# A change to a kernel

A Trainium2 kernel in raw Bass. Each change is traced through the code before it is run; then its result is given, and at the end why.

## The inputs

From the reference program:

~~~python
D_MODEL = 1024
BATCH = 1
SEQ = 128
DEPTH = 4
DEC_BATCH = 1
DEC_SEQ = 512
PAST_LEN = 128
GRID_W = 64
N_MIXERS = 3
N_FNET_LAYERS = (DEPTH + 2) // N_MIXERS
N_POOL_LAYERS = (DEPTH + 1) // N_MIXERS
N_MLA_LAYERS = DEPTH // N_MIXERS
N_FOURIER_GROUPS = 4
FOURIER_GROUP = D_MODEL // N_FOURIER_GROUPS
POOL_WINDOWS = (2, 4, 8, 16)
N_POOL_GROUPS = len(POOL_WINDOWS)
POOL_GROUP = D_MODEL // N_POOL_GROUPS
N_HEADS = 8
QK_NOPE = 128
QK_ROPE = 64
V_HEAD = 128
Q_RANK = 768
KV_RANK = 512
ROPE_AXIS = QK_ROPE // 2
ROPE_BASE = 10000.0
Q_BLOCK = 128
SM_SCALE = (QK_NOPE + QK_ROPE) ** -0.5
D_FF = 2816
CONV_W = 3
N_MOD = 6
EPS = 1e-6
kernel_name = 'hybrid_fnet_pool_mla_diffusion_step'
_drawn_inputs = setup_inputs
def setup_inputs(seed: int = 0) -> dict:
    key = jax.random.key(seed)
    ks = jax.random.split(key, 24)
    def nrm(k, shape, scale):
        return jax.random.normal(k, shape, jnp.float32) * scale
    D = D_MODEL
    return {
        'x_prompt': nrm(ks[0], (BATCH, SEQ, D), 1.0),
        'x_sample': nrm(ks[1], (DEC_BATCH, DEC_SEQ, D), 1.0),
        'cache_ckv': nrm(ks[2], (DEC_BATCH, N_MLA_LAYERS, PAST_LEN, KV_RANK), 1.0),
        'cache_kpe': nrm(ks[3], (DEC_BATCH, N_MLA_LAYERS, PAST_LEN, QK_ROPE), 1.0),
        'c': nrm(ks[4], (DEC_BATCH, D), 1.0),
        'c_ctx': nrm(ks[5], (D,), 1.0),
        'w_ada': nrm(ks[6], (DEPTH, D, N_MOD * D), D ** -0.5),
        'b_ada': nrm(ks[7], (DEPTH, N_MOD * D), 0.02),
        'w_fnet': nrm(ks[8], (N_FNET_LAYERS, D, D), D ** -0.5),
        'w_pool': nrm(ks[9], (N_POOL_LAYERS, N_POOL_GROUPS, POOL_GROUP, POOL_GROUP), POOL_GROUP ** -0.5),
        'pool_scale': 1.0 + nrm(ks[10], (N_POOL_LAYERS, D), 0.1),
        'w_dq': nrm(ks[11], (N_MLA_LAYERS, D, Q_RANK), D ** -0.5),
        'g_q': 1.0 + nrm(ks[12], (N_MLA_LAYERS, Q_RANK), 0.1),
        'w_uq': nrm(ks[13], (N_MLA_LAYERS, Q_RANK, N_HEADS * (QK_NOPE + QK_ROPE)), Q_RANK ** -0.5),
        'w_dkv': nrm(ks[14], (N_MLA_LAYERS, D, KV_RANK + QK_ROPE), D ** -0.5),
        'g_kv': 1.0 + nrm(ks[15], (N_MLA_LAYERS, KV_RANK), 0.1),
        'w_ukv': nrm(ks[16], (N_MLA_LAYERS, KV_RANK, N_HEADS * (QK_NOPE + V_HEAD)), KV_RANK ** -0.5),
        'w_o': nrm(ks[17], (N_MLA_LAYERS, N_HEADS * V_HEAD, D), (N_HEADS * V_HEAD) ** -0.5),
        'w_ffn_in': nrm(ks[18], (DEPTH, D, 2 * D_FF), D ** -0.5),
        'w_ffn_conv': nrm(ks[19], (DEPTH, CONV_W, 2 * D_FF), CONV_W ** -0.5),
        'b_ffn_conv': nrm(ks[20], (DEPTH, 2 * D_FF), 0.02),
        'w_ffn_out': nrm(ks[21], (DEPTH, D_FF, D), D_FF ** -0.5),
        'g_final': 1.0 + nrm(ks[22], (D,), 0.1),
    }
def setup_inputs(seed=0):
    import zlib
    import numpy as np
    out = dict(_drawn_inputs(seed))
    spreads = {}
    factors = {'cache_ckv': 4.129, 'cache_kpe': 7.408, 'g_q': 8.0, 'b_ffn_conv': 2.903}
    for name, (base, spread) in spreads.items():
        noise = np.random.default_rng([zlib.crc32(name.encode()), seed]).standard_normal(out[name].shape)
        drawn = base * np.exp(spread * noise) if base else spread * noise
        out[name] = __import__('jax').numpy.asarray(drawn.astype(out[name].dtype))
    for name, factor in factors.items():
        out[name] = (out[name] * factor).astype(out[name].dtype)
    return out
~~~

## The kernel

This version passes the check below. Parts that the changes do not touch are left out, as marked.

~~~python
from contextlib import ExitStack
import concourse.bass as bass
import numpy as np
from concourse import mybir
P = 128
D = 1024
KC = D // P
CTX, LAT, PAST = 128, 512, 128
GAP = 2
LAT0 = CTX + GAP
LAT1 = LAT0 + LAT
W = LAT1 + GAP
HALF = W // 2
# ... lines 14 to 34 left out
PADW = 8 + CTX + 8 + LAT + 8
# ... lines 36 to 40 left out
SEQ_COS, SEQ_SIN = LAT // 2 + 2, LAT // 2
# ... lines 42 to 46 left out
HEAD_SIZES = [RC * P, QC * P, QC * P, RC * 2 * VH, RC * P, QC * P]
T_RESULTS = [[10, 12, 14, 18, 20], [22, 24, 26, 28, 30]]
O_RESULTS = [[11, 13, 15, 19, 21], [23, 25, 27, 29, 31]]
K_RESULTS, QPE_RESULT, Q_RESULTS, ROTATION = [0, 16], 1, [2, 17], 3
# ... lines 51 to 57 stand in the diff
PIECES = [[(0, slice(0, CTX)), (1, slice(LAT0, HALF))], [(1, slice(HALF, LAT1))]]
FFN_TAIL = [list(range(KC)), list(range(KC))]
MLA_TAIL = [[2, 3, 4, 5, 6, 7], [7, 2, 3, 4, 5, 6]]
STEPS = {KC: {1: (0,), 2: (1, 2), 3: (3, 4), 4: (5,), 5: (6,), 6: (7, 8)}, 6: {1: (0, 1), 2: (2, 3, 4), 3: (5, 6), 4: (7,), 5: (8,)}}
# ... lines 62 to 70 left out
WEIGHT_PLACES = {4: [0, 1, 2, 3, 6, 7, 10, 11, 12, 13], 8: [0, 1, 4, 5, 8, 9, 12, 13, 16, 17]}
EXTRA_PLACES = {4: [4, 5, 8, 9], 8: [2, 3, 6, 7, 10, 11, 14, 15]}
EXTRA_TURNS = {4: (0, 1, 1, 0, 1, 1, 0, 0), 8: (1, 1, 1, 1, 1, 1, 1, 1)}
T_ORDER = (1, 2, 3, 4, 0)
# ... lines 75 to 80 stand in the diff
    units = [("token", 1), ("table", 0), ("table", 1), ("token", 2), ("token", 3), ("table", 2), ("token", 4),
             ("token", 0)]
    units += pe(SC1, SC1 + 1) + dve(SH1) + pe(SC1 + 2, SC1 + 3) + dve(SH1 + 1)
    for j in range(4):
# ... lines 85 to 104 left out
class Counts:
    def __init__(self):
# ... lines 107 to 112 left out
        self.stat = 0
# ... lines 114 to 122 left out
def build_backbone(nc, a):
# ... lines 124 to 129 left out
    with ExitStack() as ctx:
        sem = lambda name: ctx.enter_context(nc.semaphore(name))
        pb = lambda name, shape: ctx.enter_context(nc.psum_tensor(name, shape, f32))
        at = [(nc.sbuf_base + 31) // 32 * 32]
        def place(name, shape, dt=f32, offset=None):
            size = 4 * int(np.prod(shape[1:]))
            where = at[0] if offset is None else offset
            if offset is None:
                at[0] += size
            assert where + size <= nc.sbuf_usable_end, name
            return nc.alloc_sbuf_tensor_at(name, shape, dt, offset=where, align_bytes=4)
# ... lines 141 to 149 left out
        rows = place("rows", [P, 7, W])
        nyquist_raw = place("nyquist_raw", [P, UNIT], f32, rows_at)
        first_products = [place(f"first_products{z}", [P, UNIT], f32, rows_at + 12 * W + 4 * UNIT * z) for z in range(2)]
# ... lines 153 to 159 stand in the diff
        g_final = gains[:, QC + RC:QC + RC + KC]
        pool_scale = gains[:, QC + RC + KC:QC + RC + 2 * KC]
        edges = gains[:, QC + RC + 2 * KC:]
# ... lines 163 to 216 left out
        SUM, SQ, RSTD = 0, 1, 2
        XN = (3, 4, 5, 6)
        row = lambda i: rows[:, i, :]
        tab_cos, tab_sin = row(5), row(6)
        sum_q, rstd_q = row(3), row(4)
        probs = [row(3), row(4)]
        q_raw, q_rot = row(0), row(1)
        acc = [pb("acc0", [P, 2, 512]), pb("acc1", [P, 2, 512])]
        sacc = [pb("sacc0", [P, 2, 512]), pb("sacc1", [P, 2, 512])]
        halves = lambda t: t[:, :, 0:HALF]
# ... lines 227 to 261 left out
        rooted = sem("rooted")
# ... lines 263 to 268 left out
        setup_done = sem("setup_done")
# ... lines 270 to 301 left out
        def strip(i, size=512):
            return acc[i // 2 % 2][:, i % 2, 0:size]
# ... lines 304 to 307 left out
        def token_bank(c):
            return (acc[0], acc[1], sacc[0])[c % 3]
        def spectrum_pieces(c):
            bank = token_bank(c)
            return [(slice(first, last), bank[:, part, first - EVEN_COLS * part:last - EVEN_COLS * part], z)
# ... lines 313 to 321 left out
        def transposed_pieces(dst, src, tiles):
            flat = lambda z0, z1: dst[:, z0:z1, :].rearrange("p a b -> p (a b)")
# ... lines 324 to 326 left out
        def head_out(dst, i, h2, hh, q0):
            return dst[:, ds(4 * i + 2 * h2 + hh, 1), q0:q0 + P].rearrange("p o t -> p (o t)")
# ... lines 329 to 347 left out
        def half_bank(i):
            return acc[i // 2 % 2][:, i % 2, :]
# ... lines 350 to 352 left out
        def latent_bank(i):
            return (acc[0], acc[1], sacc[1])[i % 3]
        @block.sync
        def _(sp):
# ... lines 357 to 364 left out
        def _(pool):
# ... lines 366 to 375 left out
            def pooling():
                def scale_x(c):
                    nc.gpsimd.tensor_tensor(row(XN[c % 4]), x[:, c, :], row(RSTD), ALU.mult).then_inc(xn_ready, 1)
# ... lines 379 to 384 left out
                pool.wait_ge(rstd_done, n.stat + 2)
# ... lines 386 to 408 left out
            def ffn(layer):
                n.chunk += 2 * KC
                n.stat += 2
                for part, (_, count) in enumerate(PARTS):
# ... lines 413 to 451 left out
            for layer, kind in enumerate(MIXERS):
# ... lines 453 to 479 left out
                n.stat += {"mla": 4, "fnet": 2 * (layer > 0), "pool": 2}[kind]
                ffn(layer)
        @block.tensor
        def _(pe):
# ... lines 484 to 490 left out
            def token_halves(hi, lo):
                return [[t[:, 0:HALF], t[:, HALF:W]] for t in (hi, lo)]
            def acc_halves(p, size=HALF):
                return [acc[p][:, b, 0:size] for b in range(2)]
            def weights(slot, k, width=P):
# ... lines 496 to 509 stand in the diff
                pe.wait_ge(summed, n.squared)
                for b in range(2):
                    statistics_half(b)
# ... lines 513 to 529 left out
            def project(source, kn, ready, ready_from, more=0):
                def turn(i):
# ... lines 532 to 537 left out
                    def tile(j, k):
                        return product(acc_halves(j % 2), weights(j, k),
                                       token_halves(source[0][:, k, :], source[1][:, k, :]), k == 0, k == kn - 1)
# ... lines 541 to 554 left out
            def project_last(source, kn, ready=None, ready_from=0):
# ... lines 556 to 561 left out
                def tile(j, k):
                    return product(acc_halves(j), lhs(j, k), token_halves(source[0][:, k, :], source[1][:, k, :]),
# ... lines 564 to 571 left out
                def half_tile(i, j, b, ks):
                    for k in ks:
                        done = product([half_bank(i)[:, 0:HALF]], lhs(j, k), [[s_[:, k, SPANS[b]]] for s_ in source],
# ... lines 575 to 598 left out
            def first_tiles(outs, lhs, units, skewed):
                lags = (0, 2, 5)[:len(outs)]
                def chunk(j, k, b):
                    return product([outs[j][:, b, 0:HALF]], lhs(j, k), [[h[:, k, SPANS[b]]] for h in (h_hi, h_lo)],
                                   k == 0, k == KC - 1)
                for b in range(2):
                    for k in range(KC + lags[-1]):
                        for j, lag in enumerate(lags):
# ... lines 607 to 610 left out
                            if k == lag and b == 0:
                                wait_unit(units[j])
                                pe.wait_ge(result_taken, n.result - ((3, 1, 0)[j] if skewed else 0))
# ... lines 614 to 617 left out
                                done.then_inc(result_ready, 1)
                        if skewed and b == 0 and k == 3:
                            second_statistics()
                n.chunk += 2 * KC
# ... lines 622 to 630 stand in the diff
                lhs = lambda j, k: [w[:, k * P:(k + 1) * P] for w in ahead[j]]
                for part, (_, count) in enumerate(PARTS):
                    turn = 1 if ada_in_ffn(layer) else 2
                    def gate_or_value(i, j):
# ... lines 635 to 640 left out
                    if part == 0:
                        first_tiles([acc[0], acc[1], sacc[1]], lhs, first[:3], skewed)
                        wait_unit(first[3])
                        pe.wait_ge(rooted, n.stat)
                        for k in range(KC):
                            done = product([sacc[0][:, b, 0:HALF] for b in range(2)], lhs(3, k),
# ... lines 647 to 659 left out
            def modulation(unit, bank, column):
                u = first_place("pe", unit)
                pe.wait_ge(raw_ready[u % SLOTS], 16 * (u // SLOTS + 1))
                for k in range(KC):
                    done = nc.tensor.matmul(sacc[1][:, bank, WIDE * column:WIDE * (column + 1)],
# ... lines 665 to 667 left out
            def first_fnet():
                def token_tile(c, t):
                    bank, odd_at = token_bank(c), SEQ_SIN
                    lhs = [x_[:, t, c * P:(c + 1) * P] for x_ in (token_hi, token_lo)]
                    if t:
                        for odd, size in enumerate((SEQ_COS, SEQ_SIN)):
                            product([bank[:, odd, 0:size]], lhs, [[seq_table(p, t - 1, odd)] for p in range(2)],
                                    t == T_ORDER[0], t == LAT // P)
                    else:
                        product([bank[:, 0, SEQ_COS:EVEN_COLS]], lhs, [[ctx_table(p, 0)] for p in range(2)])
                        product([bank[:, 1, SEQ_SIN:ODD_COLS]], lhs, [[ctx_table(p, 1)] for p in range(2)]
# ... lines 679 to 730 left out
            def fold_project(layer, folds, following):
                base = n.result
                for m in range(KC):
# ... lines 734 to 739 left out
                    for part, tiles in enumerate(((0, 1, 2, 3, GROUPS), range(GROUPS + 1, FOLDED))):
                        for z, j in enumerate(tiles):
# ... lines 742 to 744 left out
                            done = product([acc[m % 2][:, part, 0:size]], lhs,
# ... lines 746 to 802 left out
            def rotate(source, out):
                for b in range(2):
                    done = nc.tensor.matmul(out[:, b, 0:HALF], perm[:], source[:, b * HALF:(b + 1) * HALF],
# ... lines 806 to 812 left out
            def latents():
                h_of = lambda k: token_halves(h_hi[:, k, :], h_lo[:, k, :])
                bank_halves = lambda i: [latent_bank(i)[:, b, 0:HALF] for b in range(2)]
                r, u = n.result, n.unit
                first_tiles(acc, lambda j, k: weights(j, k), [u, u + 1], True)
# ... lines 818 to 826 left out
                for m in range(QC):
# ... lines 828 to 830 left out
                    if m == 0:
                        pe.wait_ge(result_taken, r - 1)
                        rotate(kpe_raw, latent_bank(r - n.result))
                        r += 1
# ... lines 835 to 842 stand in the diff
                with pe.Fori(0, 2) as i:
                    for h2 in range(2):
                        r = n.result + 64 * i + 32 * h2
                        s = n.score + 20 * i + 10 * h2
# ... lines 847 to 851 left out
                        def project_unit(index, j, size, half, source, ready=None, ready_from=0):
                            pe.wait_ge(unit_done[slot(j)], use(j))
                            p = accumulator(index)
                            for k in range(size):
                                if ready is not None:
                                    pe.wait_ge(ready, ready_from + k + 1)
                                done = product(acc_halves(p, half), weights(slot(j), k),
                                               [[c[:, k, 0:half], c[:, k, half:2 * half]] for c in source],
                                               k == 0, k == size - 1)
                            done.then_inc(result_ready, 1)
                        def values(t):
                            p = accumulator(V_RESULT + t)
                            first = [0, LAT0, LAT0 + P, LAT0 + 2 * P, LAT0 + 3 * P, LAT1][t]
                            for k in range(RC):
                                done = product([acc[p][:, 0, 0:2 * VH]],
# ... lines 867 to 869 left out
                        def scores(hh, t):
# ... lines 871 to 879 left out
                            out = [sacc[b][:, z, 0:width] for z in range(banks)]
# ... lines 881 to 885 left out
                        def transpose(hh, t):
# ... lines 887 to 889 left out
                            for z in range(width * banks // P):
                                done = nc.tensor.transpose(acc[p][:, z // 4, (z % 4) * P:(z % 4 + 1) * P],
                                                           probs[(5 * hh + t) % 2][:, z * P:(z + 1) * P], ident[:])
                            done.then_inc(result_ready, 1)
                        def weigh(hh, t):
# ... lines 895 to 898 left out
                            for z in range(tiles):
                                v = z + 1 if t < 4 else 0
                                done = product([acc[p][:, 0, 0:P]],
# ... lines 902 to 910 left out
                        project_unit(QPE_RESULT, 1, QC, HALF, cq, latent_ready, 1 + RC)
                        project_unit(Q_RESULTS[0], 2, QC, HALF, cq)
                        p = accumulator(ROTATION)
                        pe.wait_ge(result_taken, r + QPE_RESULT + 1)
                        rotate(q_raw, acc[p])
# ... lines 916 to 925 left out
                        project_unit(Q_RESULTS[1], 5, QC, HALF, cq)
# ... lines 927 to 930 left out
                        scores(1, 1)
                        weigh(0, 4)
                        for t in range(5):
# ... lines 934 to 939 stand in the diff
                n.unit += 24
# ... lines 941 to 946 stand in the diff
                elif kind == "pool":
                    second_statistics()
                    pool_mix()
# ... lines 950 to 957 left out
        def _(act):
# ... lines 959 to 966 left out
            def take(r, pieces):
                act.wait_ge(result_ready, r + 1)
                for dst, src in pieces:
                    done = nc.scalar.activation(dst, src, ACT.Copy)
                done.then_inc(result_rounded, 1)
            def root(width, to=row(RSTD)):
                act.wait_ge(stat_ready, n.stat + 1)
                nc.scalar.activation(two(to), halves(sacc[0]), ACT.Sqrt, bias=eps[:], scale=1.0 / width
                                     ).then_inc(rooted, 1)
                n.stat += 1
            def root_half(b):
                act.wait_ge(stat_ready, n.stat + 1)
                nc.scalar.activation(row(RSTD)[:, SPANS[b]], sacc[0][:, b, 0:HALF], ACT.Sqrt, bias=eps[:], scale=1.0 / D
                                     ).then_inc(rooted, 1)
                n.stat += 1
            def norm_chunk(layer, shift, scale, b, c):
                act.wait_ge(xn_ready, n.chunk + c + 1)
                for z, cols in PIECES[b]:
                    done = nc.scalar.activation(h_hi[:, c, cols], row(XN[c % 4])[:, cols], ACT.Identity,
# ... lines 986 to 992 left out
            def pool_norm(layer, target):
                for c in range(KC):
# ... lines 995 to 997 left out
                    for z, (cols, to) in enumerate(((CXS, slice(PC, PC + CTX)), (LTS, slice(PL, PL + LAT)))):
                        done = nc.scalar.activation(padded[c % 2][:, to], row(XN[c % 4])[:, cols], ACT.Identity,
# ... lines 1000 to 1005 left out
            def square(source):
                nc.scalar.activation(row(SQ), source, ACT.Square).then_inc(squared, 1)
# ... lines 1008 to 1022 left out
            def square_half(m, b, r):
                act.wait_ge(result_taken, r + 1)
                nc.scalar.activation(row(SQ)[:, SPANS[b]], x[:, m, SPANS[b]], ACT.Square).then_inc(squared, 1)
# ... lines 1026 to 1091 left out
            def table(u, j):
                hi, _, size = table_pieces()[j]
# ... lines 1094 to 1100 left out
            def ffn(layer):
# ... lines 1102 to 1113 left out
                for part, (_, count) in enumerate(PARTS):
# ... lines 1115 to 1144 left out
                    if part == 0:
                        pair(0, 0, 0, acc, False)
                        pair(1 // turn, 1 % turn, 1, sacc[::-1], True, True)
                    turns = count // turn
                    with act.Fori(2 // turn if part == 0 else 0, turns - (part == 2)) as i:
                        for z in range(turn):
                            pair(i, z, turn * i + z, acc, True)
                    if part == 2:
                        for z in range(turn):
                            pair(turns - 1, z, count - turn + z, acc, True,
# ... lines 1155 to 1166 left out
            def first_fnet():
# ... lines 1168 to 1180 left out
                def first_table(j):
                    u = first_place("table", j)
                    hi, _, size = table_pieces()[j]
# ... lines 1184 to 1202 left out
                for c in range(KC):
                    act.wait_ge(result_ready, c + 1)
                    act.wait_ge(mods_taken, c // 2 + 1)
                    for cols, source, z in spectrum_pieces(c):
                        done = nc.scalar.activation(g_hi[:, c, cols], source, ACT.Copy, scale=mod[:, 0, SC1 + c, z:z + 1])
                    done.then_inc(result_rounded, 1)
# ... lines 1209 to 1215 stand in the diff
                nc.scalar.activation(g_hi[:, :, 0:SEQ_COS + 1:SEQ_COS], zero_freq[:].rearrange("p z c -> p c z"), ACT.Copy
                                     ).then_inc(zero_rounded, 1)
                n.result = KC
# ... lines 1219 to 1294 left out
            def mla(layer):
# ... lines 1296 to 1305 left out
                def latent(r, raw_, previous):
# ... lines 1307 to 1310 left out
                    nc.scalar.activation(two(row(SQ)), halves(latent_bank(r - r0)), ACT.Square).then_inc(latent_squared, 1)
# ... lines 1312 to 1354 left out
            def attend(i, h2):
# ... lines 1356 to 1361 left out
                def exponentials(hh, t):
# ... lines 1363 to 1365 left out
                    nc.scalar.activation(
                        probs[b][:, 0:width * banks].rearrange("p (a b) -> p a b", a=banks),
                        sacc[b][:, 0:banks, 0:width], ACT.Exp, bias=negtop[:, b:b + 1], scale=SM_SCALE,
                        accum_out=total[:, b:b + 1]).then_inc(exp_done, 1)
                def take_transposed(hh, t):
                    q0, k0, width, banks = Q_TILES[t]
                    index = T_RESULTS[hh][t]
                    take(r + index, transposed_pieces(pt_hi, acc[index % 2], width * banks // P))
                def take_out(hh, t):
                    index = O_RESULTS[hh][t]
                    take(r + index, [(head_out(h_hi, i, h2, hh, Q_TILES[t][0]), acc[index % 2][:, 0, 0:P])])
                def take_keys(hh):
                    p = K_RESULTS[hh] % 2
                    take(r + K_RESULTS[hh], [(k_hi[:].rearrange("p (a b) -> p a b", a=2), acc[p][:, :, 0:KHALF])])
                def take_queries(hh):
                    take(r + Q_RESULTS[hh], [(two(q_hi[:]), halves(acc[Q_RESULTS[hh] % 2]))])
# ... lines 1382 to 1388 left out
                for t in range(6):
                    take(r + V_RESULT + t, [(v_hi[:, t, :], acc[t % 2][:, 0, 0:2 * VH])])
# ... lines 1391 to 1425 left out
            act.wait_ge(setup_done, 1)
# ... lines 1427 to 1441 left out
            for z in range(2):
                act.wait_ge(y_ready, 4 * z + 4)
                act.dma_start(a["y"][4 * z:4 * z + 4, :, SPANS[0]].rearrange("c p w -> p c w"),
                              y[:, 4 * z:4 * z + 4, SPANS[0]]).then_inc(stored, 16)
            for c in range(KC):
                act.wait_ge(y_ready, KC + c + 1)
                act.dma_start(a["y"][c, :, SPANS[1]], y[:, c, SPANS[1]]).then_inc(stored, 16)
            act.wait_ge(stored, 32 + 16 * (KC + 2))
        @block.vector
        def _(dve):
            n = Counts()
            biased = [0]
            def recip(width_row):
                dve.wait_ge(rooted, n.stat + 1)
                nc.vector.reciprocal(width_row, width_row).then_inc(rstd_done, 1)
                n.stat += 1
                dve.wait_ge(rstd_done, n.stat)
            def clear_sum():
                nc.vector.memset(row(SUM), 0.0).then_inc(sum_cleared, 1)
# ... lines 1461 to 1464 left out
            def recip_half(b):
                dve.wait_ge(rooted, n.stat + 1)
                of_half = row(RSTD)[:, SPANS[b]]
                nc.vector.reciprocal(of_half, of_half).then_inc(rstd_done, 1)
                n.stat += 1
                dve.wait_ge(rstd_done, n.stat)
            def scale_half(layer, scale, b, c):
                for z, cols in PIECES[b]:
                    done = nc.vector.scalar_tensor_tensor(row(XN[c % 4])[:, cols], x[:, c, cols],
                                                          mod[:, layer % 2, scale + c, z:z + 1], row(RSTD)[:, cols],
                                                          ALU.mult, ALU.mult)
                done.then_inc(xn_ready, 1)
            def norm_step(layer, shift, scale, b, c):
# ... lines 1478 to 1481 left out
                if c:
                    dve.wait_ge(xn_ready, n.chunk + c)
                    dve.wait_ge(h_rounded, n.chunk + c)
                    for z, cols in PIECES[b]:
                        done = nc.vector.scalar_tensor_tensor(h_lo[:, c - 1, cols], row(XN[(c - 1) % 4])[:, cols],
# ... lines 1487 to 1549 left out
            def output(c, b):
                nc.vector.scalar_tensor_tensor(y[:, c, SPANS[b]], x[:, c, SPANS[b]], g_final[:, c:c + 1],
                                               row(RSTD)[:, SPANS[b]], ALU.mult, ALU.mult).then_inc(y_ready, 1)
            def project_with_units(gate, layer, more):
                first = n.ada
                for j, units in enumerate(EXTRA_TURNS[more]):
                    if more == 4:
                        update_x(j, j, gate(j), j % 2, False)
                    for _ in range(units):
# ... lines 1559 to 1564 left out
            def update_folded(layer, m, base):
                dve.wait_ge(result_ready, base + m + 1)
                gates = [[g[:, z:z + 1] for g in (mod[:, layer % 2, G1 + m, :], minus_gate[:, m, :])] for z in range(2)]
                even, odd = acc[m % 2][:, 0, :], acc[m % 2][:, 1, :]
                spans = ((0, 0, CTX, SEQ_COS, SEQ_SIN), (1, LAT0, LAT, 0, 0))
                def add(to, src, gate):
                    return nc.vector.scalar_tensor_tensor(to, src, gate, to, ALU.mult, ALU.add)
                for z, x0, size, e0, o0 in spans:
                    half = size // 2
                    add(x[:, m, x0:x0 + half + 1], even[:, e0:e0 + half + 1], gates[z][0])
                    done = add(x[:, m, x0 + size - 1:x0 + half:-1], even[:, e0 + 1:e0 + half], gates[z][0])
# ... lines 1576 to 1578 left out
                for z, x0, size, e0, o0 in spans:
                    half = size // 2
                    add(x[:, m, x0 + 1:x0 + half], odd[:, o0 + 1:o0 + half], gates[z][0])
                    done = add(x[:, m, x0 + size - 1:x0 + half:-1], odd[:, o0 + 1:o0 + half], gates[z][1])
                done.then_inc(result_taken, 1)
            def update_x(c, j, gate, pair, squares):
                dve.wait_ge(result_ready, n.result + j + 1)
                for cond_, x0, x1, bank, p0 in ((0, 0, CTX, 0, 0), (1, LAT0, HALF, 0, LAT0), (1, HALF, LAT1, 1, 0)):
                    xs = x[:, ds(c, 1), x0:x1].rearrange("p o t -> p (o t)")
                    done = nc.vector.scalar_tensor_tensor(xs, acc[pair][:, bank, p0:p0 + x1 - x0], gate(cond_), xs,
                                                          ALU.mult, ALU.add)
                done.then_inc(result_taken, 1)
                if squares:
                    dve.wait_ge(summed, n.squared + j)
                    add_square(row(SUM), n.squared + j, summed)
            def add_square(total_, index, inc, ready=squared):
                dve.wait_ge(ready, index + 1)
                nc.vector.tensor_tensor(total_, total_, row(SQ), ALU.add).then_inc(inc, 1)
            def mod_gate(layer, which):
                return lambda c: lambda z: mod[:, layer % 2, ds(which + c, 1), z:z + 1].rearrange("p o t -> p (o t)")
            def modulate(layer, index, slot, use, count, buffer=None):
# ... lines 1600 to 1602 left out
                for z, signal in enumerate((ada_summed, unit_done[slot])):
                    nc.vector.scalar_tensor_tensor(
                        out[z][:], raw[slot][:], 1.0, cond[:, z, :], ALU.mult, ALU.mult,
                        accum_out=mod[:, layer % 2, ds(index, 1), z:z + 1].rearrange("p o t -> p (o t)")
                    ).then_inc(signal, 1)
            def add_bias(layer, first, last):
                of_layer = mod[:, layer % 2, first:last, :]
                biased[0] += 1
                nc.vector.tensor_tensor(of_layer, of_layer, b_ada[:, layer % 2, first:last, :], ALU.add
# ... lines 1612 to 1615 left out
                for scale in (SC1, SC2):
                    if first <= scale < last:
                        part = mod[:, layer % 2, scale:scale + KC, :]
                        done = nc.vector.tensor_scalar(part, part, 1.0, None, ALU.add)
                done.then_inc(mod_ready, 1)
            def ffn(layer):
# ... lines 1622 to 1633 left out
                for part, (_, count) in enumerate(PARTS):
# ... lines 1635 to 1641 left out
                    def pair(i, z, banks, in_first=False):
# ... lines 1643 to 1645 left out
                        for half in range(2):
# ... lines 1647 to 1651 left out
                            nc.vector.scalar_tensor_tensor(to, halves(banks[half]), tap(0), to, ALU.mult, ALU.add
# ... lines 1653 to 1655 left out
                            nc.vector.scalar_tensor_tensor(to, halves(banks[half]), tap(2), to, ALU.mult, ALU.add
# ... lines 1657 to 1661 left out
                        nc.vector.tensor_tensor(gated[:], gated[:], conv[1][:, 1:W + 1], ALU.mult
# ... lines 1663 to 1669 left out
                    if part == 0:
                        pair(0, 0, acc, layer == 0)
                        pair(1 // turn, 1 % turn, sacc[::-1], layer == 0)
                    start = 2 // turn if part == 0 else 0
                    if part == 0 and layer == 0:
                        for i in range(2, (MODS - FIRST_MODS) // 2):
                            pair(i, 0, acc, True)
                        start = (MODS - FIRST_MODS) // 2
                    with dve.Fori(start, count // turn) as i:
                        for z in range(turn):
                            pair(i, z, acc)
# ... lines 1681 to 1695 left out
            def fold_unit(u, m):
# ... lines 1697 to 1699 left out
                nc.vector.tensor_tensor(sums[m][:, 0:4 * P], up, down, ALU.add)
# ... lines 1701 to 1705 left out
            def negate_gate(layer, first=0, last=KC):
                nc.vector.tensor_scalar(minus_gate[:, first:last, :], mod[:, layer % 2, G1 + first:G1 + last, :], -1.0,
                                        None, ALU.mult).then_inc(gate_negated, 1)
            def fold_project(layer, place_, following):
# ... lines 1710 to 1715 left out
                for m in range(KC):
# ... lines 1717 to 1723 left out
                    add_square(row(SUM), n.squared + m, summed)
                n.result = base + KC
                n.squared += KC
            def first_fnet():
# ... lines 1728 to 1730 left out
                def unit(index):
# ... lines 1732 to 1737 left out
                    for z, signal in enumerate((ada_summed, unit_done[u % SLOTS])):
                        nc.vector.scalar_tensor_tensor(
                            first_products[z][:], raw[u % SLOTS][:], 1.0, cond[:, z, :], ALU.mult, ALU.mult,
# ... lines 1741 to 1745 left out
                def take_modulations(first, count, bank, column, plus_one):
# ... lines 1747 to 1749 left out
                    source = sacc[1][:, bank, WIDE * column:WIDE * (column + count)].rearrange(
                        "p (u n) -> p u n", n=WIDE)[:, :, 0:2]
                    if plus_one:
                        return nc.vector.scalar_tensor_tensor(flat(mod), source, 1.0, flat(b_ada), ALU.add, ALU.add)
                    return nc.vector.tensor_tensor(flat(mod), source, flat(b_ada), ALU.add)
                def take_tokens(c):
# ... lines 1756 to 1758 left out
                    for cols, source, z in spectrum_pieces(c):
                        done = nc.vector.scalar_tensor_tensor(g_lo[:, c, cols], source, mod[:, 0, SC1 + c, z:z + 1],
                                                              g_hi[:, c, cols].bitcast(f32), ALU.mult, ALU.subtract)
                    done.then_inc(result_taken, 1)
                def token_lo_of(t):
                    u = first_place("token", t)
                    dve.wait_ge(token_rounded, T_ORDER.index(t) + 1)
                    nc.vector.scalar_tensor_tensor(token_lo[:, t, :], raw[u % SLOTS][:], token_rstd[:, t:t + 1],
                                                   token_hi[:, t, :].bitcast(f32), ALU.mult, ALU.subtract
# ... lines 1768 to 1798 left out
                for z in range(2):
                    done = nc.vector.tensor_tensor(zero_freq[:, z, :], zero_freq[:, z, :], mod[:, 0, SC1:SC1 + KC, 1 - z],
                                                   ALU.mult)
                done.then_inc(zero_step, 1)
                dve.wait_ge(zero_step, 1)
                for z, size in enumerate((LAT, CTX)):
                    done = nc.vector.scalar_tensor_tensor(zero_freq[:, z, :], mod[:, 0, SH1:SH1 + KC, 1 - z],
                                                          float(np.sqrt(size)), zero_freq[:, z, :], ALU.mult, ALU.add)
# ... lines 1807 to 1818 left out
                        unit(G1 + i)
                    if i in (3, 4):
                        fold_unit(first_place("fold", i - 3), i - 3)
                dve.wait_ge(nyquist_split, 1)
                clear_sum()
                gates(0)
                dve.wait_ge(loaded, SMALL_LOADS)
                n.result += FOLDED
                def late(m):
                    if m < 4:
                        unit(G1 + 4 + m)
                    if m == 4:
                        gates(1)
                        dve.wait_ge(gate_negated, 2)
# ... lines 1833 to 1873 left out
            def pool_mix(layer):
# ... lines 1875 to 1883 left out
                for z in range(2):
                    last = nc.vector.tensor_tensor(gate_pool[:, :, z], mod[:, layer % 2, G1:G1 + KC, z],
                                                   pool_scale, ALU.mult)
# ... lines 1887 to 1889 left out
                for c in range(KC):
# ... lines 1891 to 1896 left out
                    source, lo, hi = padded[c % 2], 0, PADW
# ... lines 1898 to 1900 left out
                    for level in range(levels):
# ... lines 1902 to 1905 left out
                        step(nc.vector.tensor_tensor(out[:, lo:hi], source[:, lo - back:hi - back],
                                                     source[:, lo + ahead:hi + ahead], ALU.add))
                        source = out
                    out = window[c % 2]
                    for start, size in ((PC, CTX), (PL, LAT)):
                        for side, first in enumerate((start, start + size - EDGE)):
                            of_edge = source[:, first:first + EDGE]
                            at_ = 2 * EDGE * (c // 2) + EDGE * side
                            last = nc.vector.tensor_tensor(of_edge, of_edge, edges[:, at_:at_ + EDGE], ALU.mult)
                    step(last)
                    nc.vector.scalar_tensor_tensor(out[:, PC:PL + LAT], source[:, PC:PL + LAT], 1.0 / POOL_WINDOWS[c // 2],
                                                   padded[c % 2][:, PC:PL + LAT], ALU.mult, ALU.subtract
# ... lines 1918 to 1922 left out
            def mla(layer):
# ... lines 1924 to 1934 left out
                for m in range(RC):
                    if m:
                        dve.wait_ge(result_taken, r0 + m)
                    add_square(row(SUM), m, result_taken, latent_squared)
# ... lines 1939 to 1942 left out
                nc.vector.tensor_tensor(kpe_cos[:], kpe_raw[:], tab_cos, ALU.mult).then_inc(rope_step, 1)
# ... lines 1944 to 1947 left out
                nc.vector.tensor_tensor(two(kpe_sin[:]), halves(latent_bank(6)), two(tab_sin), ALU.mult
                                        ).then_inc(result_taken, 1)
                dve.wait_ge(result_taken, r0 + 7)
                nc.vector.tensor_tensor(kpe_sin[:], kpe_sin[:], kpe_cos[:], ALU.add).then_inc(rope_step, 1)
# ... lines 1952 to 1954 left out
                recip(row(RSTD))
                def normed(raw_, gain, rstd, width=W):
                    nc.vector.scalar_tensor_tensor(raw_, raw_, gain, rstd, ALU.mult, ALU.mult
                                                   ).then_inc(latent_normed, 1)
                for m in range(RC):
                    normed(ckv_raw[:, m, :], g_kv[:, m:m + 1], row(RSTD))
# ... lines 1961 to 1986 left out
            def attend(i, h2):
# ... lines 1988 to 1991 left out
                def take_keys(hh, count):
                    take(None, rounded + count, [(k_lo[:].rearrange("p (a b) -> p a b", a=2),
                                                  k_hi[:].rearrange("p (a b) -> p a b", a=2),
                                                  acc[K_RESULTS[hh] % 2][:, :, 0:KHALF])])
                def take_queries(hh, count):
                    take(None, rounded + count, [(two(q_lo[:]), two(q_hi[:]), halves(acc[Q_RESULTS[hh] % 2]))])
                def maximum(hh, t):
# ... lines 1999 to 2002 left out
                    nc.vector.tensor_reduce(top[:, b:b + 1], sacc[b][:, 0:banks, 0:width], AX.XY, ALU.max
                                            ).then_inc(top_done, 1)
                    dve.wait_ge(top_done, k)
                    nc.vector.tensor_scalar(negtop[:, b:b + 1], top[:, b:b + 1], -SM_SCALE, None, ALU.mult
                                            ).then_inc(bias_done, 1)
                def normalise(hh, t):
# ... lines 2009 to 2015 left out
                    nc.vector.tensor_scalar(pr, pr, inverse[:, b:b + 1], None, ALU.mult).then_inc(score_taken, 1)
                def take_transposed(hh, t):
# ... lines 2018 to 2020 left out
                    take(None, rounded + index, [(lo, hi, src) for (lo, src), (hi, _) in zip(
                        transposed_pieces(pt_lo, acc[index % 2], tiles),
                        transposed_pieces(pt_hi, acc[index % 2], tiles))])
                def take_out(hh, t):
                    index = O_RESULTS[hh][t]
                    q0 = Q_TILES[t][0]
                    take(None, rounded + index, [(head_out(h_lo, i, h2, hh, q0), head_out(h_hi, i, h2, hh, q0),
                                                  acc[index % 2][:, 0, 0:P])])
                take_keys(0, 1)
                dve.wait_ge(result_ready, r + QPE_RESULT + 1)
                nc.vector.tensor_copy(two(q_raw), halves(acc[1])).then_inc(result_taken, 1)
                take_queries(0, 2)
                dve.wait_ge(result_ready, r + ROTATION + 1)
                nc.vector.tensor_tensor(two(q_rot), halves(acc[1]), two(tab_sin), ALU.mult).then_inc(result_taken, 1)
                nc.vector.tensor_tensor(q_raw, q_raw, tab_cos, ALU.mult).then_inc(rope_step, 1)
                dve.wait_ge(result_taken, r + ROTATION + 1)
                dve.wait_ge(rope_step, ropes + 1)
                nc.vector.tensor_tensor(q_rot, q_rot, q_raw, ALU.add).then_inc(rope_step, 1)
                dve.wait_ge(result_rounded, rounded + 3)
                nc.vector.tensor_tensor(qpe_lo[:], q_rot, qpe_hi[:].bitcast(f32), ALU.subtract).then_inc(rope_step, 1)
                for t in range(6):
                    take(None, rounded + V_RESULT + t, [(v_lo[:, t, :], v_hi[:, t, :], acc[t % 2][:, 0, 0:2 * VH])])
# ... lines 2043 to 2062 left out
                for t in range(5):
                    take_transposed(1, t)
                    if t < 4:
                        normalise(1, t + 1)
                    if t < 3:
# ... lines 2068 to 2073 stand in the diff
                else:
                    first_fnet()
                ffn(layer)
            recip_half(1)
# ... lines 2078 to 2122 left out
    for layer, kind in enumerate(MIXERS):
# ... lines 2124 to 2149 left out
        for part, (first, count) in enumerate(PARTS):
# ... lines 2151 to 2187 left out
def _edges():
# ... lines 2189 to 2193 left out
    return np.broadcast_to(out.reshape(1, -1), (P, out.size))
def _columns(v):
    return np.moveaxis(v.reshape(*v.shape[:-1], -1, P), -1, -2)
def kernel(**inputs):
# ... lines 2198 to 2205 left out
    arrays = {
        "stream": _stream(w),
        "x": _tokens(w["x_prompt"][0].T, w["x_sample"][0].T),
        "cond": np.broadcast_to(np.stack([w["c_ctx"], w["c"][0]]), (P, 2, D)),
# ... lines 2210 to 2212 left out
        "gains": np.concatenate([_columns(w["g_q"][0]), _columns(w["g_kv"][0]), _columns(w["g_final"]),
# ... lines 2214 to 2217 left out
        "perm": swap,
        "ident": np.eye(P, dtype=np.float32),
        "ones": np.ones((P, P), np.float32),
# ... lines 2221 to 2233 left out
~~~

## The check

Each version is built for the chip and then run in the instruction-level simulator with its race detector on. The run must end, and the outputs must be finite and agree with the reference within bounds. A version can fail by a data race, a semaphore race, a deadlock, NaN or inf, wrong values, a read of memory that it has not written, or a refusal by the build. The simulator fills memory that was never written with NaN and refuses most reads of bytes that still belong to an earlier tile.

## Change 1, to the kernel above

~~~diff
--- before.py
+++ after.py
@@ -51,7 +51,7 @@
 V_RESULT = 4
 Q_TILES = [(LAT0 + P * t, LAT0, SHALF, 2) for t in range(4)] + [(0, 0, CTX, 1)]
 FIRST_LOADS = 16 * 2
-SMALL_LOADS = 16 * 5
+SMALL_LOADS = 16 * 4
 TABLES_MLA, TABLES_ROPE = 16, 32
 EDGE = 8
 SPANS = [slice(0, HALF), slice(HALF, W)]
@@ -75,6 +75,8 @@
 C_ORDER = (5, 6, 7, 8, 0, 1, 2, 3, 4)
 TABLE_UNITS = 3
 WIDE = 32
+IDLE_BEFORE_STATISTICS, IDLE_BEFORE_FFN = 34, {0: 48, 1: 56, 3: 36}
+IDLE_IN_LATENTS, IDLE_IN_HEAD = 22, (0, 0, 7, 12, 7)
 def first_units():
     pe = lambda *units: [("pe", u) for u in units]
     dve = lambda *units: [("dve", u) for u in units]
@@ -153,7 +155,7 @@
         mod = place("mod", [P, 2, MODS, 2])
         b_ada = place("b_ada", [P, 2, MODS, 2])
         conv_w = place("conv_w", [P, 2 * PAIRS, 4])
-        ident, ones, perm = place("ident", [P, P]), place("ones", [P, P]), place("perm", [P, P])
+        ident, ones, perm = place("ident", [P, P]), place("ones", [P, P], f32r), place("perm", [P, P])
         cond_columns = place("cond_columns", [P, KC, WIDE], f32, rows_at + 12 * W + 8 * UNIT)
         gains = place("gains", [P, QC + RC + 2 * KC + 2 * EDGE * len(POOL_WINDOWS)])
         g_q, g_kv = gains[:, 0:QC], gains[:, QC:QC + RC]
@@ -496,14 +498,18 @@
                 return [w[slot % 2][:, k * width:(k + 1) * width] for w in (w_hi, w_lo)]
             def uses(*units):
                 return [(u % SLOTS, u // SLOTS + 1) for u in units]
+            def keep_busy(bank, count):
+                for _ in range(count):
+                    nc.tensor.matmul(bank[:, 0:2 * P], ones[:], ones[:].rearrange("p (a b) -> p a b", a=1).broadcast_to([P, 2, P]),
+                                     start=True, stop=True)
             def statistics(source):
                 for b in range(2):
-                    done = nc.tensor.matmul(sacc[0][:, b, 0:HALF], ones[:], source[:, b * HALF:(b + 1) * HALF],
+                    done = nc.tensor.matmul(sacc[0][:, b, 0:HALF], ones[:].bitcast(f32), source[:, b * HALF:(b + 1) * HALF],
                                             start=True, stop=True)
                 done.then_inc(stat_ready, 1)
                 n.stat += 1
             def statistics_half(b):
-                nc.tensor.matmul(sacc[0][:, b, 0:HALF], ones[:], row(SUM)[:, SPANS[b]], start=True, stop=True
+                nc.tensor.matmul(sacc[0][:, b, 0:HALF], ones[:].bitcast(f32), row(SUM)[:, SPANS[b]], start=True, stop=True
                                  ).then_inc(stat_ready, 1)
                 n.stat += 1
             def both_statistics():
@@ -622,9 +628,12 @@
             def ffn(layer):
                 skewed = MIXERS[layer] == "mla"
                 if not skewed:
+                    keep_busy(sacc[0][:, 0, :], IDLE_BEFORE_STATISTICS)
                     both_statistics()
                 if layer == 0:
                     pe.wait_ge(mods_taken, 5)
+                if not skewed:
+                    keep_busy(sacc[1][:, 1, :], IDLE_BEFORE_FFN[layer])
                 ahead = [(w_hi[0], w_lo[0]), (w_hi[1], w_lo[1]), *w_next]
                 gap = 4 if ada_in_ffn(layer) else 2
                 first = [n.unit + u for u in (0, 1, gap, gap + 1)]
@@ -835,8 +844,9 @@
                     if m == 1:
                         pe.wait_ge(result_taken, n.result + RC)
                         statistics(row(SUM))
+                pe.wait_ge(rooted, n.stat)
+                keep_busy(sacc[0][:, 0, :], IDLE_IN_LATENTS)
                 pe.wait_ge(result_taken, r)
-                pe.wait_ge(rooted, n.stat)
                 statistics(sum_q)
                 n.result, n.unit = r, u
             def attention():
@@ -934,6 +944,7 @@
                             transpose(1, t)
                             if t < 3:
                                 scores(1, t + 2)
+                            keep_busy(acc[1][:, 1, :], IDLE_IN_HEAD[t])
                             weigh(1, t)
                 n.result += 128
                 n.score += 40
@@ -941,6 +952,7 @@
             for layer, kind in enumerate(MIXERS):
                 if layer == 0:
                     first_fnet()
+                    pe.wait_ge(setup_done, 2)
                     pe.wait_ge(loaded, SMALL_LOADS)
                 elif kind == "fnet":
                     fnet()
@@ -1209,7 +1221,7 @@
                     if c == 1:
                         act.dma_start(x[:], a["x"].rearrange("c p w -> p c w")).then_inc(loaded, 16)
                     if c == 2:
-                        for dst, name in ((ident, "ident"), (ones, "ones"), (perm, "perm"), (gains, "gains")):
+                        for dst, name in ((ident, "ident"), (perm, "perm"), (gains, "gains")):
                             act.dma_start(dst[:], a[name]).then_inc(loaded, 16)
                 nc.scalar.preload_act_table(ACT.Sqrt)
                 act.wait_ge(zero_step, 2)
@@ -2068,6 +2080,7 @@
                         maximum(1, t + 2)
                     take_out(1, t)
             nc.vector.memset(eps[:], EPS).then_inc(setup_done, 1)
+            nc.vector.memset(ones[:], 1.0).then_inc(setup_done, 1)
             for layer, kind in enumerate(MIXERS):
                 if layer:
                     {"fnet": fnet, "pool": pool_mix, "mla": mla}[kind](layer)
~~~

### Trace

1. The hunks in order.
   - `SMALL_LOADS` goes from 80 to 64 (semaphore `loaded`).
   - New constants: 34; {0: 48, 1: 56, 3: 36}; 22; (0, 0, 7, 12, 7).
   - `ones` becomes an `f32r` tile of the same shape.
   - `keep_busy` is added: `count` matmuls of `ones` into columns 0:256 of a given PSUM bank. The statistics matmuls now read `ones[:].bitcast(f32)`.
   - `ffn` on PE: filler into `sacc[0][:, 0, :]` before `both_statistics()`, and into `sacc[1][:, 1, :]` after it and after the `mods_taken` wait.
   - `latents`: the `rooted` wait moves ahead of `result_taken`, with filler into `sacc[0][:, 0, :]` between them.
   - Attention: filler into `acc[1][:, 1, :]` before `weigh(1, t)`.
   - PE main loop: `pe.wait_ge(setup_done, 2)` after `first_fnet()`.
   - ACT: the `ones` DMA is dropped.
   - DVE: `memset(ones[:], 1.0)` increments `setup_done`.

2. The load count. Issued now: `x` at c == 1, then `ident`, `perm`, `gains` at c == 2. That is 4 × 16 = 64, equal to the new `SMALL_LOADS`. Before, five loads gave 80, equal to the old constant. Had the constant stayed, PE and DVE would have waited for ever; both waits use the name, so both move to 64. All four completions are needed to reach 64, so no partial set can satisfy the wait.

3. Who writes `ones`, and is it written before the first read? The writer is now `nc.vector.memset(ones[:], 1.0).then_inc(setup_done, 1)`, second after the `eps` memset. DVE is strict FIFO by the Trainium skill's TensorE page, so `setup_done` is 1 after `eps` and 2 after `ones`. ACT's `act.wait_ge(setup_done, 1)` wants only `eps`, which is the first of the two increments. Can that wait be met by the wrong increment? Both come from one engine in one order, so 1 always means `eps` is written. PE waits for 2 before `ffn(0)`, the first printed place that reads `ones`. The printed `first_fnet` on PE has no statistics call; its left-out lines ran earlier under code in which PE's own wait for the `ones` DMA came only after `first_fnet()`, so a read of `ones` there is unlikely.
   The memset comes much earlier than the old DMA did. Could it hit another tile's bytes? `place("ones", [P, P], f32r)` has no offset, so it takes fresh bytes from `at[0]`; the printed explicit offsets all start from `rows_at`. Size is still 512 bytes per partition, so no address moves.

4. Operand legality of `keep_busy`. The stationary operand is `ones[:]`, [128, 128]. The moving operand is `ones` viewed as [128, 1, 128] and broadcast to [128, 2, 128]: partitions step one row, the middle step is 0, the inner step 1, which is a legal read. It has 256 columns, and the output `bank[:, 0:2 * P]` has 256 fp32 columns, 1024 bytes of one 2 KiB bank. Both operands are `f32r`, so the dtypes agree. The shapes are [128, 256] against [128, 2, 128]; the element counts agree, and whether the builder wants equal ranks is not shown. The statistics calls bitcast back to `f32`, matching the `f32` moving rows; 1.0 has the same bits, so sums do not change. Writing a 4-byte `f32r` tile in SBUF by memset breaks no stated rule, though a builder check on it is not visible.

5. Filler into `sacc[0][:, 0, :]` in `ffn`, which now precedes the `summed` wait of `both_statistics`. Is an ACT or DVE reader still on that bank? In the first fnet layer `token_bank(c)` is `sacc[0]` for c = 2 and 5, read by ACT into `g_hi` and DVE into `g_lo`. Later tiles c = 6, 7 use `acc[0]`, `acc[1]`; `strip` and the fold projection use `acc` too. `fold_project` consumes data made from all token chunks, including chunk 5's `g_lo`, whose DVE write follows both reads (`g_lo` subtracts the `g_hi` that ACT made). The filler comes after those matmuls in PE order, and they could not start until the bank had been drained. The exact waits of the folds are left out, but this data dependence must be waited for.
   For layer 1, `second_statistics()` writes `sacc[0][:, 1]` and the first half was written earlier; ACT's `root_half` reads both. GpSimd waits `rstd_done, n.stat + 2` before it scales, and DVE's reciprocal waits on `rooted`. The pooled chunks that PE multiplies follow from that, so both roots finish before the filler.
   Layer 2 is `mla`, hence `skewed`, and skips both fillers; the missing key 2 is never looked up.

6. Filler into `sacc[1][:, 1, :]`. Layer 0: DVE reads modulation results from `sacc[1]`. `pe.wait_ge(mods_taken, 5)` stands before this filler, not after, and is the same guard that released `sacc[1]` for `first_tiles`. Layers 1 and 3: the last user of `sacc[1]` is the previous FFN's early pairs, followed by many `acc` results with `result_taken` waits and then the whole mixer; the fnet and pool code shown does not use `sacc[1]`. Afterwards `first_tiles` starts each half at k == 0 with its own start flag, so filler values are overwritten. Both writers are TensorE, in issue order. The start flag clears bits of that bank only, and no group is open there.

7. Latents. `pe.wait_ge(rooted, n.stat)` now precedes the filler. `statistics(row(SUM))` raised `n.stat`, and `root` increments `rooted` after reading both halves of `sacc[0]`. So the reader is done before bank 0 is overwritten. The query latents sit in `latent_bank`: `acc[0]`, `acc[1]`, `sacc[1]`, never `sacc[0]`. Does the swap make a cycle? At this point PE has issued every latent product; ACT's root needs `stat_ready`, already given, and neither wait needs anything PE does after the other. Both waits were there before, consecutively, so swapping them leaves the same joint condition before `statistics(sum_q)`.

8. Filler in the heads, `acc[1][:, 1, :]`, counts 0, 0, 7, 12, 7. `T_RESULTS[1]` is 22 to 30, all even, so transposes land in `acc[0]`. `O_RESULTS[1]` is 23 to 31, all odd: `acc[1][:, 0, 0:P]`, bank 0. ACT and DVE may be reading result 25 in bank 0 at t = 2 while the filler writes bank 1; the PSUM page of the Trainium skill says different banks run clean.
   The last two-bank reader of `acc[1]` is `take_queries(1)`, result 17, `halves(acc[1])`. Results 19, 21, 23 and 25 went into `acc[1]` before t = 2's filler. Each reuse of `acc[1]` must wait for the earlier result to be taken; `accumulator`'s body is left out, but result 19 overwrites bank 0 of the same result 17 and its take increments only after the last read. So bank 1 is free by t = 2.
   On t = 3 and 4 nothing new reads bank 1. After t = 4 the next turn's result 1 starts `acc[1]` afresh with k == 0. The `sacc` banks used by `scores` are untouched.

9. Counts. `keep_busy` increments no semaphore and changes no `n` field, so `result_ready`, `stat_ready` and the `Fori` offsets of 64 and 32 are unaffected. It reads only `ones`, which nobody writes after start-up.

10. Weighing. The riskiest new access is the filler into `sacc[0][:, 0, :]` ahead of the `summed` wait; in layer 0 it closes by the token data that `fold_project` consumes and, in the pool layer, by `pool.wait_ge(rstd_done, n.stat + 2)`. The head filler closes by the parity of `O_RESULTS` and its separate bank. What remains is an unseen builder view on the broadcast operand or the `f32r` memset. No fault was found; the forecast is a pass.

Verdict before the run: it passes the check (chance of passing: 86 in 100).

### Result

The version was refused by the build.

~~~text
AssertionError: memset: ap has dtype dt.float32r, which MEMSET cannot write (the compiler back end fails NEFF generation with NCC_IXCG864, an ISA check); memset a float32 bitcast of the access pattern instead, ap.bitcast(dt.float32), which fills it with the constant's float32 bits (a float32r matmul truncates the low 12 mantissa bits of whatever the tile holds)
  line 2241, in kernel: build_backbone(nc, aps)
  line 1462, in build_backbone: @block.vector
  line 2083, in _: nc.vector.memset(ones[:], 1.0).then_inc(setup_done, 1)
~~~

## Trying a fix

Step 4 touched this line and let it pass: it held that a memset of the 4-byte `f32r` tile breaks no stated rule, while leaving a builder check open; step 10 named it again as a remaining doubt. The message is that check: `ones`, now placed as `f32r`, reaches `nc.vector.memset(ones[:], 1.0)`, and MEMSET cannot write `dt.float32r`. The memset must write through an `f32` bitcast.

~~~diff
--- before.py
+++ after.py
@@ -2081,5 +2081,5 @@
                     take_out(1, t)
             nc.vector.memset(eps[:], EPS).then_inc(setup_done, 1)
-            nc.vector.memset(ones[:], 1.0).then_inc(setup_done, 1)
+            nc.vector.memset(ones[:].bitcast(f32), 1.0).then_inc(setup_done, 1)
             for layer, kind in enumerate(MIXERS):
                 if layer:
~~~

The bitcast gives MEMSET a `float32` destination over the same bytes, and 1.0 has zero low mantissa bits, so the `f32r` filler and the `f32` statistics both read exact ones. Count and order of `setup_done` stay. What may still show is a fault the refusal hid: a builder rule on an `f32r` operand written as `f32`, the rank of the broadcast operand, or a race of a filler with a bank's reader. A pass is likely. Chance of passing: 80 in 100.

The patched version passed the check.

The run confirms that `nc.vector.memset(ones[:].bitcast(f32), 1.0)` is accepted and that the whole change then passes the check; it was not run on a chip. The patch cures the fault for the check and gives up no part of the change: the early memset, the dropped load and the fillers all stay, and no order is added. The fillers were not tested one by one, so the pass proves none of them alone.

## Why change 1 failed

The rule that decides is about the dtype of the output operand: a memset may not write float32r, whatever the element size. It comes from the assertion; the remedy of a float32 bitcast comes from there too.

Before the change `ones` was a tile of the default dtype and a DMA filled it, and the printed code shows neither a memset of it nor a float32r view of it. The new memset on an `f32` tile would not meet this refusal; the retyped `place` makes its operand float32r. The retype alone would not have been safe either: the old DMA of `ones` was issued from ACT, and the DMA page of the Trainium skill says that a float32r destination always casts and that only a DMA issued from GpSimd may cast.

On a chip. The build refuses this version, so no program exists and nothing reaches a chip.

The trace in hindsight. Step 4 went wrong. It reached the deciding operand and closed it with "Writing a 4-byte `f32r` tile in SBUF by memset breaks no stated rule, though a builder check on it is not visible", resting on the absence of a rule; step 10 named the memset as a remaining risk and still forecast a pass. Element size was taken to settle legality, where the dtypes that the instruction may write settle it.

The printed code gave a warning: `ones` changes from the default `f32` to `f32r` in the same change that adds its memset, while the other printed memsets, of `eps` and `row(SUM)`, write tiles with no printed `f32r`. The rule itself had to be known.

The broadcast operand, the other builder doubt of steps 4 and 10, was no fault: the patched version keeps it and passed. The bank arguments of steps 7 and 8 do not bear on the refusal.

To carry over. When a change retypes a tile to float32r for matmul use, check every instruction that writes the tile against the dtypes that instruction may write; a memset of a float32r access pattern is refused by the build, and a float32 bitcast of the same bytes is accepted.
